# A change to a kernel

A Trainium2 kernel in Tile. Each change is traced through the code before it is run; then its result is given, and at the end why.

## The inputs

From the reference program:

~~~python
D_MODEL = 2048
BATCH = 1
SEQ = 256
DEPTH = 2
N_EVEN = (DEPTH + 1) // 2
N_ODD = DEPTH // 2
A_HEAD_DIM = 64
A_HEADS = D_MODEL // 128
A_KV_HEADS = A_HEADS // 8
A_WIDTH = A_HEADS * A_HEAD_DIM
A_KV_WIDTH = A_KV_HEADS * A_HEAD_DIM
WINDOW = 128
A_BLOCK = 128
ROPE_THETA = 10000.0
B_HEAD_DIM = 128
B_HEADS = (D_MODEL // 2) // B_HEAD_DIM
B_WIDTH = B_HEADS * B_HEAD_DIM
B_CHUNK = 16
LB_FLOOR = 1e-30
C_HEAD_DIM = 128
C_HEADS = D_MODEL // C_HEAD_DIM
C_WIDTH = C_HEADS * C_HEAD_DIM
C_BLOCK = 128
EVEN_SPLITS = [A_WIDTH, A_KV_WIDTH, A_KV_WIDTH, A_WIDTH, B_WIDTH, B_WIDTH, B_WIDTH, B_WIDTH]
EVEN_IN = sum(EVEN_SPLITS)
EVEN_MIX = A_WIDTH + B_WIDTH
ODD_IN = 4 * C_WIDTH
EPS = 1e-6
HEAD_DIM = 128
N_HEADS = D_MODEL // HEAD_DIM
BRANCH_WIDTH = N_HEADS * HEAD_DIM
DSWA_PATTERNS = ((128, 1), (512, 4), (2048, 16))
N_GROUPS = 3
DSWA_QBLOCK = 128
MOBA_BLOCK = 256
MOBA_TOPK = 3
MOBA_QCHUNK = 16
N_MIXERS = 2
N_A = (DEPTH + 1) // 2
N_B = DEPTH // 2
NEG = -1e30
def setup_inputs(seed=0):
    out = dict(first_inputs(seed))
    for name, value in second_inputs(seed + 1).items():
        if name != "x":
            out[name + "_2"] = value
    return out
def setup_inputs(seed=0):
    import zlib
    import numpy as np
    out = dict(_drawn_inputs(seed))
    spreads = {}
    factors = {'ln_even': 4.323,
     'q_norm_a': 8.0,
     'k_norm_a': 8.0,
     'sinks_a': 8.0,
     'g_norm_b': 6.285,
     'ln_odd': 5.235,
     'norm_w_2': 8.0,
     'mod_b_2': 5.685,
     'final_norm_w_2': 2.843}
    for name, (base, spread) in spreads.items():
        noise = np.random.default_rng([zlib.crc32(name.encode()), seed]).standard_normal(out[name].shape)
        drawn = base * np.exp(spread * noise) if base else spread * noise
        out[name] = __import__('jax').numpy.asarray(drawn.astype(out[name].dtype))
    for name, factor in factors.items():
        out[name] = (out[name] * factor).astype(out[name].dtype)
    return out
~~~

## The kernel

This version passes the check below. Parts that the changes do not touch are left out, as marked.

~~~python
from collections import deque
from contextlib import ExitStack
import numpy as np
import concourse.bass as bass
import concourse.tile as tile
from concourse import mybir
from concourse._compat import with_exitstack
F32 = mybir.dt.float32
F32R = mybir.dt.float32r
I32 = mybir.dt.int32
AF = mybir.ActivationFunctionType
ALU = mybir.AluOpType
AX = mybir.AxisListType
D = 2048
NT = 256
NKC = 16
EPS = 1e-6
NEG = -1e30
RAW_B, HI_B, LO_B = 4, 5, 4
PAGE_B, T2_B = 9, 10
C_ID, C_ONE, C_NONE, C_NU, C_LT, C_LE, C_LET, C_GTT, C_COS, C_SIN = (
    0, 128, 256, 384, 512, 640, 768, 896, 1024, 1088)
C_W = 1152
L_W = 1536
def _consts():
    i = np.arange(128)
    cp = np.zeros((128, C_W), np.float32)
    cp[:, C_ID:C_ID + 128] = np.eye(128)
    cp[:, C_ONE:C_ONE + 128] = 1.0
    cp[:, C_NONE:C_NONE + 128] = -1.0
    cp[:, C_NU:C_NU + 128] = -(i[:, None] > i[None, :]).astype(np.float32)
    cp[:, C_LT:C_LT + 128] = i[:, None] < i[None, :]
    cp[:, C_LE:C_LE + 128] = i[None, :] <= i[:, None]
    cp[:, C_LET:C_LET + 128] = i[:, None] <= i[None, :]
    cp[:, C_GTT:C_GTT + 128] = i[:, None] > i[None, :]
    half = 32
    inv = (1.0 / (np.float32(10000.0) ** (np.arange(half, dtype=np.float32) / np.float32(half))))
# ... lines 38 to 45 left out
        same = (i[:, None] // (2 * m)) == (i[None, :] // (2 * m))
# ... lines 47 to 58 left out
    def __init__(self):
        self.hi = [None] * 4
        self.lo = [None] * 4
class Chunk:
    def __init__(self, w, c0, n, mode="x", bm=False, done=None, done_b=None, kind="in"):
        self.w, self.c0, self.n, self.mode, self.bm = w, c0, n, mode, bm
        self.done, self.done_b, self.kind = done, done_b, kind
        self.ps = None
        self.pieces = []
        self.started = set()
class Raw:
    def __init__(self, kind, src, k, n):
        self.kind, self.src, self.k, self.n = kind, src, k, n
        self.t = None
        self.left = 0
class Piece:
    def __init__(self, raw, k0, nk, n, kc0):
        self.raw, self.k0, self.nk, self.n, self.kc0 = raw, k0, nk, n, kc0
        self.hi = self.lo = None
class ModUnit:
    def __init__(self, raw, part, col, kg, j):
        self.raw, self.part, self.col, self.kg, self.j = raw, part, col, kg, j
@with_exitstack
def two_stacks_kernel(ctx: ExitStack, tc: tile.TileContext, A, out, layers="EODM"):
    nc = tc.nc
    V, S, G, PE = nc.vector, nc.scalar, nc.gpsimd, nc.tensor
    P = lambda **k: ctx.enter_context(tc.tile_pool(**k))
    p_c = P(name="c", bufs=1)
    p_act = P(name="act", bufs=12)
    p_raw = P(name="raw", bufs=RAW_B)
    p_hi = P(name="whi", bufs=HI_B)
    p_lo = P(name="wlo", bufs=LO_B)
    p_pg = P(name="pg", bufs=PAGE_B)
    p_t2 = P(name="t2", bufs=T2_B)
    p_sm = P(name="sm", bufs=40)
    p_ps = P(name="ps", bufs=2, space=bass.MemoryType.PSUM)
    p_pb = P(name="pb", bufs=4, space=bass.MemoryType.PSUM)
    p_dr = P(name="dr", bufs=1, space=bass.MemoryType.DRAM)
    def page(n="pg"):
        return p_pg.tile([128, 1024], F32, tag="pg", name=n)
    def t2(n="t2"):
        return p_t2.tile([128, 512], F32, tag="t2", name=n)
    def sm(n="sm"):
        return p_sm.tile([128, 16], F32, tag="sm", name=n)
    def bank(n="bk"):
        return p_pb.tile([128, 512], F32, tag="b", name=n)
    def act32r(n):
        return p_act.tile([128, 4, 256], F32R, tag="a", name=n)
    def mm(o, l, r, start=True, stop=True, **k):
        PE.matmul(o, l, r, start=start, stop=stop, skip_group_check=True, **k)
    def tr(o, i):
        PE.transpose(o, i, ident)
    def act(o, i, f, **k):
        S.activation(o, i, f, **k)
    def tt(o, a, b, op):
        V.tensor_tensor(o, a, b, op=op)
    def ts(o, a, s1, s2, op0, op1=None):
        if op1 is None:
            V.tensor_scalar(o, a, s1, None, op0=op0)
        else:
            V.tensor_scalar(o, a, s1, s2, op0=op0, op1=op1)
    def stt(o, a, s, b, op0, op1):
        V.scalar_tensor_tensor(o, a, s, b, op0=op0, op1=op1)
    MUL, ADD, SUB, MAX, MIN = ALU.mult, ALU.add, ALU.subtract, ALU.max, ALU.min
    x = p_c.tile([128, 2, D], F32, name="x")
    cp = p_c.tile([128, C_W], F32, name="cp")
    mh = p_c.tile([128, 16], F32, name="mh")
    cs = p_c.tile([128, 16], F32, name="cs")
    x1 = p_c.tile([1, 128], F32, name="x1")
    ident = cp[:, C_ID:C_ID + 128]
    ones = cp[:, C_ONE:C_ONE + 128]
    pri, bg = deque(), deque()
    width = [2]
    def adv(g):
        try:
            next(g)
            return True
        except StopIteration:
            return False
    def pump(npri=1):
        for _ in range(npri):
            if pri and not adv(pri[0]):
                pri.popleft()
        for g in list(bg)[:width[0]]:
            if not adv(g):
                bg.remove(g)
    def flush_pri():
        while pri:
            if not adv(pri[0]):
                pri.popleft()
    def flush_until(cond, what):
        n = 0
        while not cond():
            pump()
            n += 1
            assert n < 4000, what
# ... lines 155 to 159 left out
    def dma_ahead(most=RAW_B):
        while raws and live_raw[0] < most:
            r = raws.popleft()
            r.t = p_raw.tile([128, 2048], F32, tag="r", name="raw")
            nc.sync.dma_start(r.t.rearrange("p (k n) -> p k n", n=r.n), r.src)
            live_raw[0] += 1
    def raw_done(r):
        r.left -= 1
        if r.left == 0:
            live_raw[0] -= 1
    def split_hi():
        while hi_ptr and n_hi[0] < HI_B and hi_ptr[0].raw.t is not None:
            p = hi_ptr.popleft()
            p.hi = p_hi.tile([128, 1024], F32R, tag="h", name="whi")
            act(p.hi, p.raw.t[:, p.k0 * p.n:(p.k0 + p.nk) * p.n], AF.Copy)
            n_hi[0] += 1
    def split_lo(maxmod=2):
        nm = 0
        while units:
            u = units[0]
            if u.raw.t is None:
                return
            if isinstance(u, ModUnit):
                if nm >= maxmod:
                    return
                nm += 1
                mod_unit(u)
            else:
                if n_lo[0] >= LO_B or u.hi is None:
                    return
                u.lo = p_lo.tile([128, 1024], F32R, tag="l", name="wlo")
                V.tensor_sub(u.lo, u.raw.t[:, u.k0 * u.n:(u.k0 + u.nk) * u.n], u.hi.bitcast(F32))
                n_lo[0] += 1
            units.popleft()
            raw_done(u.raw)
            dma_ahead()
    def ahead():
        split_hi()
        split_lo()
        dma_ahead()
        split_hi()
    def release(p):
        p.hi = p.lo = None
        n_hi[0] -= 1
        n_lo[0] -= 1
    mod_acc = {}
    mod_cols = {}
    mod_row = {}
    def mod_unit(u):
        key = (u.part, u.col)
        src = u.raw.t[:, u.j * 512:(u.j + 1) * 512]
        kc = u.kg * 4 + u.j
        if kc == 0:
            mod_acc[key] = t2("macc")
            ts(mod_acc[key], src, cs[:, 0:1], None, MUL)
        else:
            stt(mod_acc[key], src, cs[:, kc:kc + 1], mod_acc[key], MUL, ADD)
        if kc == NKC - 1:
            bg.appendleft(mod_fin(key))
    def mod_fin(key):
        part, col = key
        acc = mod_acc.pop(key)
        if col == 0:
            mod_cols[part] = sm("mcol")
        mc = mod_cols[part]
        yield
        yield
        bk = bank("mb")
        for j in range(4):
            mm(bk[:, j:j + 1], acc[:, j * 128:(j + 1) * 128], ones[:, 0:1])
        V.tensor_copy(mc[:, col * 4:col * 4 + 4], bk[:, 0:4])
        yield
        if col == 3:
            yield
            i, p = part
            bk = bank("mr")
            tr(bk[0:16, 0:128], mc[:, 0:16])
            r = t2("mrow")
            G.dma_start(r[0:16, 0:128], A["mod_b_2"][i, p * D:(p + 1) * D].rearrange("(a b) -> a b", b=128))
            if p == 1:
                G.dma_start(r[0:16, 128:256], A["norm_w_2"][i].rearrange("(a b) -> a b", b=128))
            tt(r[0:16, 0:128], r[0:16, 0:128], bk[0:16, 0:128], ADD)
            if p == 1:
                stt(r[0:16, 0:128], r[0:16, 0:128], 1.0, r[0:16, 128:256], ADD, MUL)
            dr = p_dr.tile([D], F32, name=f"mod{i}{p}")
            G.dma_start(dr.rearrange("(a b) -> a b", b=128), r[0:16, 0:128])
            mod_row[part] = dr
    def mod_units(parts):
        us = []
        for part in parts:
            i, p = part
            wv = A["mod_w_2"][i].rearrange("(p k) n -> p k n", k=16)
            for col in range(4):
                for kg in range(4):
                    c0 = p * D + col * 512
                    r = Raw("m", wv[:, kg * 4:kg * 4 + 4, c0:c0 + 512], 4, 512)
                    r.left = 4
                    for j in range(4):
                        us.append(ModUnit(r, part, col, kg, j))
        return us
    def silu_gen(ps, dst, after=None):
        a = dst
        act(a, ps, AF.Abs)
        yield
        act(a, a, AF.Exp, scale=-1.0)
        yield
        act(a, a, AF.Ln, bias=1.0)
        yield
        stt(a, ps, 0.0, a, MIN, SUB)
        yield
        act(a, a, AF.Exp)
        yield
        tt(a, a, ps, MUL)
        if after is not None:
            after()
    def silu2_gen(ps, dst):
        act(dst, ps, AF.Tanh, scale=0.5)
        yield
        stt(dst, dst, 1.0, ps, ADD, MUL)
    class Norm:
# ... lines 280 to 289 left out
        def prefetch(self, c0, n):
            t = t2("sb")
            G.dma_start(t[:, 0:n], self.s_src()[c0:c0 + n].partition_broadcast(128))
            self.sb[c0] = t
        def load_shift(self):
            if self.sh_src is not None:
                self.sh = [page("sh"), page("sh")]
                for k in range(2):
                    G.dma_start(self.sh[k], self.sh_src()[k * 1024:(k + 1) * 1024].partition_broadcast(128))
        def chunk(self, c0, n, bs, last=True):
            if self.ss is None:
                self.ss = sm("ss")
                V.memset(self.ss, 0.0)
            q = c0 // 512
            if self.xs[q] is None:
                self.xs[q] = p_act.tile([128, 2, 512], F32, tag="a", name="xs")
            o = c0 - q * 512
            for b in bs:
                j = t2("junk")
                act(j[:, 0:n], x[:, b, c0:c0 + n], AF.Square,
                    accum_out=self.ss[:, b * 8 + self.idx[b]:b * 8 + self.idx[b] + 1])
                self.idx[b] += 1
            sb = self.sb[c0]
            if len(bs) == 2:
                tt(self.xs[q][:, :, o:o + n], x[:, :, c0:c0 + n],
                   sb[:, None, 0:n].to_broadcast([128, 2, n]), MUL)
            else:
                b = bs[0]
                tt(self.xs[q][:, b, o:o + n], x[:, b, c0:c0 + n], sb[:, 0:n], MUL)
        def rstd(self, b):
            r = sm("rstd")
            V.tensor_reduce(r[:, 0:1], self.ss[:, b * 8:b * 8 + 8], axis=AX.X, op=ADD)
            ts(r[:, 0:1], r[:, 0:1], 1.0 / D, EPS, MUL, ADD)
            G.tensor_tensor(r[:, 1:2], r[:, 0:1], mh[:, 0:1], op=ALU.pow)
            self.r[b] = r[:, 1:2]
        def hq(self, b):
            self.h[b] = [page("h"), page("h")]
            for q in range(4):
                o = self.h[b][q // 2][:, (q % 2) * 512:(q % 2) * 512 + 512]
                if self.sh is not None:
                    stt(o, self.xs[q][:, b, :], self.r[b],
                        self.sh[q // 2][:, (q % 2) * 512:(q % 2) * 512 + 512], MUL, ADD)
                else:
                    ts(o, self.xs[q][:, b, :], self.r[b], None, MUL)
        def T(self, b, q, ht):
            if ht.hi[q] is None:
                ht.hi[q] = act32r("hhi")
                ht.lo[q] = act32r("hlo")
            src = self.h[b][q // 2]
            bk = bank("hT")
            for j in range(4):
                c = (q % 2) * 512 + j * 128
                tr(bk[:, j * 128:(j + 1) * 128], src[:, c:c + 128])
            bv = bk.rearrange("p (k t) -> p k t", k=4)
            hi = ht.hi[q][:, :, b * 128:(b + 1) * 128]
            act(hi, bv, AF.Copy)
            V.tensor_sub(ht.lo[q][:, :, b * 128:(b + 1) * 128], bv, hi.bitcast(F32))
    yt = [Act()]
    def yT_gen(pg, q, gate=None):
        Y = yt[0]
        yield
        while gate is not None and not gate():
            yield
        yield
        yv = pg.rearrange("p (b f) -> p b f", b=2)
        Y.hi[q] = hi = act32r("yhi")
        lo = act32r("ylo")
        for k2 in range(2):
            bk = bank("yT")
            for k in range(2):
                for b in range(2):
                    kc = k2 * 2 + k
                    tr(bk[:, (k * 2 + b) * 128:(k * 2 + b + 1) * 128], yv[:, b, kc * 128:(kc + 1) * 128])
            bv = bk.rearrange("p (k t) -> p k t", k=2)
            act(hi[:, k2 * 2:k2 * 2 + 2, :], bv, AF.Copy)
            V.tensor_sub(lo[:, k2 * 2:k2 * 2 + 2, :], bv, hi[:, k2 * 2:k2 * 2 + 2, :].bitcast(F32))
            yield
        Y.lo[q] = lo
    def v3(ps):
        return ps.rearrange("p (b f) -> p b f", b=2)
    def ev_T(ps, scale, dst):
        t = page("qk")
        act(t, ps, AF.Copy, scale=scale)
        tv = t.rearrange("p (b f) -> p b f", b=2)
        yield
        o = page("qkT")
        for k2 in range(2):
            bk = bank("qkT")
            for k in range(2):
                for b in range(2):
                    hh = k2 * 2 + k
                    tr(bk[:, (k * 2 + b) * 128:(k * 2 + b + 1) * 128], tv[:, b, hh * 128:(hh + 1) * 128])
            if k2 == 0:
                act(o[:, 0:512], bk, AF.Copy)
            else:
                V.tensor_copy(o[:, 512:1024], bk)
            yield
        dst.append(o.rearrange("p (h t) -> p h t", h=4))
    def ev_copy(ps, dst):
        t = page("v")
        act(t, ps, AF.Copy)
        dst.append(t.rearrange("p (b f) -> p b f", b=2))
        yield
    def ev_silu(ps, dst):
        t = page("sg")
        yield from silu_gen(ps, t)
        dst.append(t.rearrange("p (b f) -> p b f", b=2))
    def ev_silu2(ps, dst):
        t = page("sg")
        yield from silu2_gen(ps, t)
        dst.append(t.rearrange("p (b f) -> p b f", b=2))
    def layer_E():
        cl = p_c.tile([128, L_W], F32, tag="cl", name="cl")
        nc.sync.dma_start(cl, A["const_e"])
        W = A["w_in_even"][0]
        tb = p_pg.tile([128, 1024], F32, tag="pg", name="ropetab")
        ms = p_t2.tile([128, 512], F32, tag="t2", name="emisc")
        gn = ms[:, 0:128]
        qw, kw = ms[:, 128:192], ms[:, 192:256]
        sinkb = ms[:, 256:272]
        lb = ms[:, 272:280]
        lbt = ms[:, 280:288]
        colA = ms[:, 288:296]
        colC = ms[:, 296:304]
        colCA = ms[:, 304:312]
        col1 = ms[:, 312:320]
        colk = ms[:, 320:328]
        G.dma_start(qw, A["q_norm_a"][0].partition_broadcast(128))
        G.dma_start(kw, A["k_norm_a"][0].partition_broadcast(128))
        G.dma_start(sinkb, A["sinks_a"][0].partition_broadcast(128))
        G.dma_start(gn, A["g_norm_b"][0].partition_broadcast(128))
        G.dma_start(lbt, A["lower_bounds"][0].rearrange("(h p) -> p h", p=128))
        cos = cp[:, C_COS:C_COS + 64].rearrange("p (b f) -> p b f", b=2)
        sin = cp[:, C_SIN:C_SIN + 64].rearrange("p (b f) -> p b f", b=2)
        tabs = []
        def prepare():
            for k, (w, sc) in enumerate([(qw, 0.125), (kw, 1.0)]):
                Ct = tb[:, k * 256:k * 256 + 128].rearrange("p (b f) -> p b f", b=2)
                St = tb[:, k * 256 + 128:k * 256 + 256].rearrange("p (b f) -> p b f", b=2)
                w1 = w[:, None, 0:32].to_broadcast([128, 2, 32])
                w2 = w[:, None, 32:64].to_broadcast([128, 2, 32])
                stt(Ct[:, :, 0:32], cos, sc, w1, MUL, MUL)
                stt(Ct[:, :, 32:64], cos, sc, w2, MUL, MUL)
                stt(St[:, :, 0:32], sin, -sc, w2, MUL, MUL)
                stt(St[:, :, 32:64], sin, sc, w1, MUL, MUL)
                tabs.append((Ct, St))
            tt(lb, lbt, lbt, SUB)
            act(lb, lb, AF.Exp)
            V.reciprocal(colA, lb)
            tt(lb, lb, colA, MUL)
            tt(lb, lb, lb, SUB)
            ts(col1, lb, -1.0, 1.0, MUL, ADD)
            ts(colA, lb, 1e-30, None, MAX)
            tt(colk, lb, colA, SUB)
            act(colC, col1, AF.Ln)
            act(colA, colA, AF.Ln, scale=float(2.0 ** 60))
            ts(colA, colA, float(60 * np.log(2.0)), None, SUB)
            tt(colCA, colC, colA, SUB)
        st = {}
        def rope(src, H, tab, outp):
            Ct, St = tab
            n = H * 64
# ... lines 452 to 498 left out
        def ev_q(ps, c):
            aqr = page("aqr")
            yield from rope(v3(ps), 8, tabs[0], aqr.rearrange("p (b h d) -> p b h d", b=2, d=64))
            yield
            yield
            qT = page("aqT").rearrange("p (k t) -> p k t", k=4)
            av = aqr.rearrange("p (b f) -> p b f", b=2)
            for b in range(2):
                bk = bank("aqT")
                for k in range(4):
                    tr(bk[:, k * 128:(k + 1) * 128], av[:, b, k * 128:(k + 1) * 128])
                act(qT[:, :, b * 128:(b + 1) * 128], bk.rearrange("p (k t) -> p k t", k=4), AF.Copy)
                yield
            st["q", c] = qT
            st["y", c] = page("ya").rearrange("p (b f) -> p b f", b=2)
            st["ny", c] = 0
            for p in range(4):
                bg.append(pair(c, p))
        def ev_g(ps, c):
            t = page("ag")
            yield from silu_gen(ps, t)
            while st["ny", c] < 4:
                yield
            y = st.pop(("y", c)).rearrange("p b f -> p (b f)")
            tt(y, y, t, MUL)
            bg.appendleft(yT_gen(y, c, gate=late))
# ... lines 525 to 607 left out
        def ev_bq(ps, hf):
            t = page("bq")
            yield from silu_gen(ps, t)
            st["bq", hf] = t
            bg.append(levels(hf))
        def ev_bi(ps, hf):
            t = page("bi")
            act(t, ps, AF.Copy)
            st["bi", hf] = t.rearrange("p (b f) -> p b f", b=2)
            yield
# ... lines 618 to 623 left out
        def levels(hf):
# ... lines 625 to 639 left out
            def expo(l):
                m = 1 << l
                E = page("E")
                act(vw(E, m)[:, :, 1, :], vw(Pp, m)[:, :, 1, :], AF.Exp)
                act(vw(E, m)[:, :, 0, :], vw(Sp, m)[:, :, 0, :], AF.Exp)
                return E
# ... lines 646 to 670 left out
            E = expo(0)
# ... lines 672 to 674 left out
            for l in range(1, 8):
# ... lines 676 to 679 left out
                E = En
# ... lines 681 to 715 left out
            for b in range(2):
                tt(h4(os_[b]), h4(os_[b]), r2[:, b * 4:b * 4 + 4, None].to_broadcast([128, 4, 128]), MUL)
                tt(yv[:, b, :], os_[b], sg[:, b, :], MUL)
            bg.appendleft(yT_gen(y, 2 + hf, gate=None))
            yield
        ch = []
        c = lambda c0, n, f, mode="x", bm=False: ch.append(Chunk(W, c0, n, mode, bm, done=f))
        c(1024, 256, lambda ps: pri.append(ev_kv(ps)), bm=True)
        for k in range(2):
            c(3328 + 512 * k, 512, lambda ps, k=k: pri.append(ev_f(ps, k)), "w")
            c(2304 + 512 * k, 512, lambda ps, k=k: pri.append(ev_bq(ps, k)), "w")
            c(4352 + 512 * k, 512, lambda ps, k=k: pri.append(ev_bi(ps, k)))
            c(5376 + 512 * k, 512, lambda ps, k=k: pri.append(ev_bg(ps, k)))
        for k in range(2):
            c(512 * k, 512, lambda ps, k=k: pri.append(ev_q(ps, k)))
        for k in range(2):
            c(1280 + 512 * k, 512, lambda ps, k=k: pri.append(ev_g(ps, k)))
        return ch, None
    def layer_O():
        W = A["w_in_odd"][0]
        def head(st, h):
            qT, kT, v, sg, y = st["q"][0], st["k"][0], st["v"][0], st["g"], st["y"]
            z = bank("z")
            mm(z[:, 0:256], kT[:, h, 0:128], qT[:, h, :])
            mm(z[:, 256:384], kT[:, h, 128:256], qT[:, h, 128:256])
            a = t2("oa")[:, 0:384]
            z = z[:, 0:384]
            act(a, z, AF.Abs)
            act(a, a, AF.Exp, scale=-1.0)
            act(a, a, AF.Ln, bias=1.0)
            yield
            nl = t2("onl")[:, 0:384]
            ls = t2("ols")[:, 0:384]
            stt(nl, z, 0.0, a, MAX, ADD)
            stt(ls, z, 0.0, a, MIN, SUB)
            dg = lambda t: t.rearrange("p (a b) -> p a b", b=128)[:, 0:3:2, :]
            lt = cp[:, None, C_LT:C_LT + 128].to_broadcast([128, 2, 128])
            tt(dg(nl), dg(nl), lt, MUL)
            yield
            yield
            rc = bank("rc")
            nu, no = cp[:, C_NU:C_NU + 128], cp[:, C_NONE:C_NONE + 128]
            mm(rc[:, 0:256], nu, nl[:, 0:256], stop=False)
            mm(rc[:, 128:256], no, nl[:, 256:384], start=False)
            mm(rc[:, 256:384], nu, nl[:, 256:384], start=False)
            tt(ls, ls, rc[:, 0:384], ADD)
            act(ls, ls, AF.Exp)
            yield
            tt(dg(ls), dg(ls), lt, MUL)
            yield
            yield
            while not st["g"]:
                yield
            o = bank("oO")
            vh = lambda b: v[:, b, h * 128:(h + 1) * 128]
            mm(o[:, 0:128], ls[:, 0:128], vh(0))
            mm(o[:, 128:256], ls[:, 128:256], vh(0), stop=False)
            mm(o[:, 128:256], ls[:, 256:384], vh(1), start=False)
            tt(y[:, :, h * 128:(h + 1) * 128], o[:, 0:256].rearrange("p (b f) -> p b f", b=2),
               st["g"][0][:, :, h * 128:(h + 1) * 128], MUL)
            st["n"] += 1
            if st["n"] == 4:
                bg.appendleft(yT_gen(st["yp"], st["i"], gate=late if st["i"] >= 2 else None))
                st.clear()
            yield
        def start(st):
            st["yp"] = page("yO")
            st["y"] = st["yp"].rearrange("p (b f) -> p b f", b=2)
            for h in range(4):
                bg.append(head(st, h))
        def then(gen, f):
            yield from gen
            f()
        ch = []
        for g in range(4):
            st = {"q": [], "k": [], "v": [], "g": [], "n": 0, "i": g}
            add512(ch, W, g * 512, g == 0,
                   lambda ps, st=st: pri.append(ev_T(ps, 128.0 ** -0.5, st["q"])))
            add512(ch, W, 2048 + g * 512, False, lambda ps, st=st: pri.append(ev_T(ps, 1.0, st["k"])))
            add512(ch, W, 4096 + g * 512, False,
                   lambda ps, st=st: pri.append(then(ev_copy(ps, st["v"]), lambda: start(st))))
            add512(ch, W, 6144 + g * 512, False, lambda ps, st=st: pri.append(ev_silu(ps, st["g"])))
        return ch, None
    def add512(ch, W, c0, first, f):
        if not first:
            ch.append(Chunk(W, c0, 512, "x", False, done=f))
            return
        ch.append(Chunk(W, c0, 256, "x", True, done=lambda ps: None))
        a = ch[-1]
        ch.append(Chunk(W, c0 + 256, 256, "x", False, done=f))
        ch[-1].join = a
    def layer_DM(which):
        W = A["a_w_in_2"][0] if which == "D" else A["b_w_in_2"][0]
        NG = 3 if which == "D" else 1
        cl_h = []
        def setup():
            if which == "D" or "D" not in layers:
                t = p_c.tile([128, L_W], F32, tag="cl", name="cld")
                nc.sync.dma_start(t, A["const_d"])
                cl_h.append(t)
                dm_const[:] = [t]
            else:
                cl_h.append(dm_const[0])
        def head(st, tri, g, h):
            hg = st["i"] * 4 + h
            slope = float(2.0 ** (-8.0 * (hg + 1) / 16))
            qT, kT, v = tri["q"][0], tri["k"][0], tri["v"][0]
            dm = cl_h[0][:, (g if which == "D" else 3) * 384:(g if which == "D" else 3) * 384 + 384]
            sp = bank("s")
            mm(sp[:, 0:128], qT[:, h, 0:128], kT[:, h, 0:128])
            mm(sp[:, 128:384], qT[:, h, 128:256], kT[:, h, :])
            s = t2("sD")
            stt(s[:, 0:384], dm, -slope, sp[:, 0:384], MUL, ADD)
            yield
            m = sm("mD")
            V.tensor_reduce(m[:, 0:1], s[:, 0:128], axis=AX.X, op=MAX, negate=True)
            V.tensor_reduce(m[:, 1:2], s[:, 128:384], axis=AX.X, op=MAX, negate=True)
# ... lines 833 to 841 left out
            if g > 0:
                tt(mo[:, 2:4], mo[:, 2:4], m[:, 4:6], MUL)
                tt(m[:, 2:4], m[:, 2:4], mo[:, 2:4], ADD)
            pb = bank("pT")
            for k in range(3):
                tr(pb[:, k * 128:(k + 1) * 128], s[:, k * 128:(k + 1) * 128])
            pT = t2("pTD")
            act(pT[:, 0:384], pb[:, 0:384], AF.Copy)
            yield
            yield
            last = g == NG - 1
            if last:
                while not st["z"]:
                    yield
            o = bank("oD")
            vh = lambda b: v[:, b, h * 128:(h + 1) * 128]
            mm(o[:, 0:128], pT[:, 0:128], vh(0))
            mm(o[:, 128:256], pT[:, 128:256], vh(0), stop=False)
            mm(o[:, 128:256], pT[:, 256:384], vh(1), start=False)
            orun = st["o"][:, :, h * 128:(h + 1) * 128]
            ov = o[:, 0:256].rearrange("p (b f) -> p b f", b=2)
            if last:
                ts(m[:, 6:8], m[:, 2:4], 2.0, None, MUL)
                V.reciprocal(m[:, 8:10], m[:, 6:8])
            if g == 0 and not last:
                act(orun, ov, AF.Copy)
            elif g > 0:
                for b in range(2):
                    stt(orun[:, b, :], orun[:, b, :], m[:, 4 + b:5 + b], ov[:, b, :], MUL, ADD)
            if last:
                src = ov if NG == 1 else orun
                for b in range(2):
                    stt(orun[:, b, :], src[:, b, :], m[:, 8 + b:9 + b],
                        st["z"][0][:, b, h * 128:(h + 1) * 128], MUL, MUL)
                st["n"] += 1
                if st["n"] == 4:
                    bg.appendleft(yT_gen(st["yp"], st["i"], gate=late if st["i"] >= 2 else None))
                    st.clear()
            else:
                st["m", h] = m
            tri["n"] += 1
            if tri["n"] == 4:
                tri.clear()
            yield
        def start(st, tri, g):
            if g == 0:
                st["yp"] = page("yD")
                st["o"] = st["yp"].rearrange("p (b f) -> p b f", b=2)
            for h in range(4):
                bg.append(head(st, tri, g, h))
        def then(gen, f):
            yield from gen
            f()
        ch = []
        for i in range(4):
            st = {"z": [], "n": 0, "i": i}
            for g in range(NG):
                tri = {"q": [], "k": [], "v": [], "n": 0}
                b0 = g * 3 * D + i * 512
                add512(ch, W, b0, i == 0 and g == 0,
                       lambda ps, tri=tri: pri.append(ev_T(ps, 128.0 ** -0.5, tri["q"])))
                add512(ch, W, b0 + D, False, lambda ps, tri=tri: pri.append(ev_T(ps, 1.0, tri["k"])))
                add512(ch, W, b0 + 2 * D, False,
                       lambda ps, tri=tri, st=st, g=g: pri.append(
                           then(ev_copy(ps, tri["v"]), lambda: start(st, tri, g))))
            add512(ch, W, 3 * NG * D + i * 512, False, lambda ps, st=st: pri.append(ev_silu2(ps, st["z"])))
        return ch, setup
    dm_const = []
    late_flag = [False]
    def late():
        return late_flag[0]
    def out_chunks(w, gate, nxt):
        ch = []
        for c0, n in ((0, 512), (512, 512), (1024, 512), (1536, 256), (1792, 256)):
            bm = c0 == 1792
            def evac(ps, bs, c0=c0, n=n, bm=bm):
                pv = v3(ps)[:, :, 0:n]
                gb = gates.pop(c0) if gate is not None and bs[-1] == 1 else gates.get(c0)
                if gate is not None:
                    if len(bs) == 2:
                        tmp = page("gx").rearrange("p (b f) -> p b f", b=2)[:, :, 0:n]
                        tt(tmp, pv, gb[:, None, 0:n].to_broadcast([128, 2, n]), MUL)
                        yield
# ... lines 925 to 948 left out
                def done_b(ps, b, evac=evac):
                    flush_pri()
                    for _ in evac(ps, [b]):
                        pass
# ... lines 953 to 960 left out
    def store(nn, b):
        ov = out[0].rearrange("(b p) f -> p b f", p=128)
        for q in range(4):
            o = t2("fo")
            ts(o, nn.xs[q][:, b, :], nn.r[b], None, MUL)
            nc.sync.dma_start(ov[:, b, q * 512:(q + 1) * 512], o)
# ... lines 967 to 990 left out
    with tc.manual_schedule():
# ... lines 992 to 994 left out
        def load_x(b):
            for k in range(2):
                nc.sync.dma_start(x[:, b, k * 1024:(k + 1) * 1024], xv[:, b, k * 1024:(k + 1) * 1024])
# ... lines 998 to 1026 left out
        def silu_c():
            G.dma_start(cs, A["c_2"][0].rearrange("(p k) -> p k", k=16))
            yield
            e1, e2 = sm("c1"), sm("c2")
            act(e1, cs, AF.Abs)
            act(e1, e1, AF.Exp, scale=-1.0)
            act(e1, e1, AF.Ln, bias=1.0)
            yield
            stt(e2, cs, 0.0, e1, MIN, SUB)
            act(e2, e2, AF.Exp)
            yield
            tt(cs, cs, e2, MUL)
        norm = norms[0]
        lnr = [page("lnr"), page("lnr")]
        for k in range(2):
            S.dma_start(lnr[k][0:1, :], norm.s_src()[k * 1024:(k + 1) * 1024].unsqueeze(0))
        load_x(0)
        nc.sync.dma_start(cp, A["const_p"])
        dma_ahead(1)
        load_x(1)
        dma_ahead()
        V.memset(x1, 1.0)
        for q in range(4):
            norm.sb[q * 512] = bk = bank("lnb")
            mm(bk, x1, lnr[q // 2][0:1, (q % 2) * 512:(q % 2) * 512 + 512])
        for b in range(2):
            for c0 in range(0, D, 512):
                norm.chunk(c0, 512, [b])
            norm.rstd(b)
            norm.hq(b)
            if b == 0:
                split_hi()
                split_lo()
        norm.sb.clear()
        del lnr
        def mm_step(c, p, bs, act_, kcs=None):
            flush_until(lambda: (split_hi(), split_lo(), dma_ahead(), p.lo is not None)[-1], "split")
            if c.ps is None:
                while len(pri) > 1 and getattr(c, "join", None) is None:
                    pump()
                c.ps = c.join.ps if getattr(c, "join", None) is not None else \
                    p_ps.tile([128, 1024], F32, tag="m", name="ps")
                c.off = 256 if getattr(c, "join", None) is not None else 0
            hi = p.hi.rearrange("p (k n) -> p k n", n=p.n)
            lo = p.lo.rearrange("p (k n) -> p k n", n=p.n)
            for k in range(p.nk):
                kc = p.kc0 + k
                ah, al = act_.hi[kc // 4][:, kc % 4, :], act_.lo[kc // 4][:, kc % 4, :]
                if c.mode == "x":
                    pv = c.ps.rearrange("p (b f) -> p b f", b=2)
                    for b in bs:
                        o = pv[:, b, c.off:c.off + c.n]
                        w = slice(b * 128, (b + 1) * 128)
                        st_ = kc == c.k_first
                        mm(o, ah[:, w], hi[:, k, :], start=st_, stop=False)
                        mm(o, ah[:, w], lo[:, k, :], start=False, stop=False)
                        mm(o, al[:, w], hi[:, k, :], start=False, stop=kc == c.k_last)
                else:
                    pv = c.ps.rearrange("p (f t) -> p f t", f=4)
                    for f in range(4):
                        w = slice(f * 128, (f + 1) * 128)
                        st_ = kc == c.k_first and f % 2 == 0
                        mm(pv[:, f, :], hi[:, k, w], ah, start=st_, stop=False)
                        mm(pv[:, f, :], hi[:, k, w], al, start=False, stop=False)
                        mm(pv[:, f, :], lo[:, k, w], ah, start=False, stop=kc == c.k_last)
        for li, (l, ch, setup, oc, po) in enumerate(plans):
            norm, nxt = norms[li], norms[li + 1]
            width[0] = 3 if l == "E" else 2
            yt[0] = Act()
            late_flag[0] = False
            if setup is not None:
                setup()
            for ci, c in enumerate(ch):
                if c.bm:
                    ht = norm.ht
                    if li == 0:
                        for q in range(3):
                            norm.T(0, q, ht)
                    hooks = {(0, 0): [(0, 3)], (0, 3): [(1, 0)], (1, 0): [(1, 1)], (1, 1): [(1, 2)], (1, 2): [(1, 3)]}
                    for b in range(2):
                        for j, p in enumerate(c.pieces):
                            for tb_, tq in hooks.get((b, j), []):
                                norm.T(tb_, tq, ht)
                            mm_step(c, p, [b], ht)
                            if b == 1:
                                release(p)
                            ahead()
                            pump()
                    norm.h.clear()
                    norm.sh = None
                    norm.xs = None
                else:
                    for j, p in enumerate(c.pieces):
                        mm_step(c, p, [0, 1], ht)
# ... lines 1121 to 1144 left out
            def need(q):
                flush_until(lambda: yt[0].lo[q] is not None, f"y{q}")
# ... lines 1147 to 1187 left out
_INS = ['x', 'ln_even', 'w_in_even', 'q_norm_a', 'k_norm_a', 'sinks_a', 'lower_bounds', 'g_norm_b', 'w_out_even',
        'ln_odd', 'w_in_odd', 'w_out_odd', 'c_2', 'norm_w_2', 'mod_w_2', 'mod_b_2', 'a_w_in_2', 'a_w_out_2',
        'b_w_in_2', 'b_w_out_2', 'final_norm_w_2']
def kernel(**inputs):
# ... lines 1192 to 1197 left out
    src = {n: np.ascontiguousarray(inputs[n]) for n in _INS}
    src["const_p"], src["const_e"], src["const_d"] = _consts()
    for name, a in src.items():
        arrays[f"in_{name}_dram"] = a
        aps[name] = nc.dram_tensor(f"in_{name}_dram", a.shape, _mybir.dt.from_np(a.dtype), kind="ExternalInput").ap()
    o = nc.dram_tensor("out_0_dram", (1, NT, D), F32, kind="ExternalOutput").ap()
# ... lines 1204 to 1208 left out
~~~

## The check

Each version is built for the chip and then run in the instruction-level simulator with its race detector on. The run must end, and the outputs must be finite and agree with the reference within bounds. A version can fail by a data race, a semaphore race, a deadlock, NaN or inf, wrong values, a read of memory that it has not written, or a refusal by the build. The simulator fills memory that was never written with NaN and refuses most reads of bytes that still belong to an earlier tile. Tile gives a tile its slot at its first write; tiles of one tag take their slots in the order in which the code first writes them, while other ready work may be reordered; a deadlock over slots is found when the kernel is built. The race detector takes semaphore waits and drains, with what follows from them, as order. Queue order serves between TensorE's matmuls and transposes, except in the row-tile case below; on another engine it does not order a compute instruction's write after an earlier compute instruction's read, whatever the distance. It also counts as data races, when nothing orders them, two engines on one PSUM bank and 32-partition quadrant, reads included; two matmuls from different row tiles of one tiling mode into one bank and quadrant; and two Pool instructions in which different Q7 cores both read or both write the same 16 partitions, the cores being counted from each operand's start partition. A wait on an engine's compute instruction covers its earlier compute instructions. Most reads of SBUF or PSUM bytes last written under another tensor's name are refused, padding included.

## Change 1, to the kernel above

~~~diff
--- before.py
+++ after.py
@@ -17,7 +17,7 @@
 EPS = 1e-6
 NEG = -1e30
 RAW_B, HI_B, LO_B = 4, 5, 4
-PAGE_B, T2_B = 9, 10
+PAGE_B, T2_B = 10, 10
 C_ID, C_ONE, C_NONE, C_NU, C_LT, C_LE, C_LET, C_GTT, C_COS, C_SIN = (
     0, 128, 256, 384, 512, 640, 768, 896, 1024, 1088)
 C_W = 1152
@@ -96,8 +96,8 @@
     p_dr = P(name="dr", bufs=1, space=bass.MemoryType.DRAM)
     def page(n="pg"):
         return p_pg.tile([128, 1024], F32, tag="pg", name=n)
-    def t2(n="t2"):
-        return p_t2.tile([128, 512], F32, tag="t2", name=n)
+    def t2(n="t2", dt=F32):
+        return p_t2.tile([128, 512], dt, tag="t2", name=n)
     def sm(n="sm"):
         return p_sm.tile([128, 16], F32, tag="sm", name=n)
     def bank(n="bk"):
@@ -125,6 +125,7 @@
     mh = p_c.tile([128, 16], F32, name="mh")
     cs = p_c.tile([128, 16], F32, name="cs")
     x1 = p_c.tile([1, 128], F32, name="x1")
+    cr = p_c.tile([128, 2], F32R, name="cr")
     ident = cp[:, C_ID:C_ID + 128]
     ones = cp[:, C_ONE:C_ONE + 128]
     pri, bg = deque(), deque()
@@ -203,7 +204,6 @@
         n_hi[0] -= 1
         n_lo[0] -= 1
     mod_acc = {}
-    mod_cols = {}
     mod_row = {}
     def mod_unit(u):
         key = (u.part, u.col)
@@ -217,33 +217,32 @@
         if kc == NKC - 1:
             bg.appendleft(mod_fin(key))
     def mod_fin(key):
-        part, col = key
+        (i, p), col = key
         acc = mod_acc.pop(key)
+        c0 = p * D + col * 512
+        r = t2("mrow")
+        G.dma_start(r[0:1, :], A["mod_b_2"][i, c0:c0 + 512].unsqueeze(0))
+        nw = None
+        if p == 1:
+            nw = t2("mnw")
+            G.dma_start(nw[0:1, :], A["norm_w_2"][i, col * 512:(col + 1) * 512].unsqueeze(0))
+        hi, lo = t2("mhi", F32R), t2("mlo", F32R)
+        yield
+        act(hi, acc, AF.Copy)
+        yield
+        V.tensor_sub(lo, acc, hi.bitcast(F32))
+        yield
+        yield
+        bk = bank("mb")
+        mm(bk[0:1, :], cr[:, 0:1], hi, stop=False)
+        mm(bk[0:1, :], cr[:, 0:1], lo, start=False)
+        tt(r[0:1, :], r[0:1, :], bk[0:1, :], ADD)
+        if p == 1:
+            yield
+            stt(r[0:1, :], r[0:1, :], 1.0, nw[0:1, :], ADD, MUL)
         if col == 0:
-            mod_cols[part] = sm("mcol")
-        mc = mod_cols[part]
-        yield
-        yield
-        bk = bank("mb")
-        for j in range(4):
-            mm(bk[:, j:j + 1], acc[:, j * 128:(j + 1) * 128], ones[:, 0:1])
-        V.tensor_copy(mc[:, col * 4:col * 4 + 4], bk[:, 0:4])
-        yield
-        if col == 3:
-            yield
-            i, p = part
-            bk = bank("mr")
-            tr(bk[0:16, 0:128], mc[:, 0:16])
-            r = t2("mrow")
-            G.dma_start(r[0:16, 0:128], A["mod_b_2"][i, p * D:(p + 1) * D].rearrange("(a b) -> a b", b=128))
-            if p == 1:
-                G.dma_start(r[0:16, 128:256], A["norm_w_2"][i].rearrange("(a b) -> a b", b=128))
-            tt(r[0:16, 0:128], r[0:16, 0:128], bk[0:16, 0:128], ADD)
-            if p == 1:
-                stt(r[0:16, 0:128], r[0:16, 0:128], 1.0, r[0:16, 128:256], ADD, MUL)
-            dr = p_dr.tile([D], F32, name=f"mod{i}{p}")
-            G.dma_start(dr.rearrange("(a b) -> a b", b=128), r[0:16, 0:128])
-            mod_row[part] = dr
+            mod_row[i, p] = p_dr.tile([D], F32, name=f"mod{i}{p}")
+        G.dma_start(mod_row[i, p][col * 512:(col + 1) * 512].unsqueeze(0), r[0:1, :])
     def mod_units(parts):
         us = []
         for part in parts:
@@ -365,42 +364,43 @@
             V.tensor_sub(lo[:, k2 * 2:k2 * 2 + 2, :], bv, hi[:, k2 * 2:k2 * 2 + 2, :].bitcast(F32))
             yield
         Y.lo[q] = lo
+    def yS_gen(pg, q, gate=None):
+        Y = yt[0]
+        yield
+        while gate is not None and not gate():
+            yield
+        Y.hi[q] = hi = act32r("yhi")
+        lo = act32r("ylo")
+        src = pg.rearrange("p (k t) -> p k t", k=4)
+        act(hi, src, AF.Copy)
+        yield
+        V.tensor_sub(lo, src, hi.bitcast(F32))
+        Y.lo[q] = lo
     def v3(ps):
         return ps.rearrange("p (b f) -> p b f", b=2)
     def ev_T(ps, scale, dst):
-        t = page("qk")
+        t = page("qkT")
         act(t, ps, AF.Copy, scale=scale)
-        tv = t.rearrange("p (b f) -> p b f", b=2)
-        yield
-        o = page("qkT")
-        for k2 in range(2):
-            bk = bank("qkT")
-            for k in range(2):
-                for b in range(2):
-                    hh = k2 * 2 + k
-                    tr(bk[:, (k * 2 + b) * 128:(k * 2 + b + 1) * 128], tv[:, b, hh * 128:(hh + 1) * 128])
-            if k2 == 0:
-                act(o[:, 0:512], bk, AF.Copy)
-            else:
-                V.tensor_copy(o[:, 512:1024], bk)
-            yield
-        dst.append(o.rearrange("p (h t) -> p h t", h=4))
+        dst.append(t.rearrange("p (h t) -> p h t", h=4))
+        yield
     def ev_copy(ps, dst):
         t = page("v")
         act(t, ps, AF.Copy)
         dst.append(t.rearrange("p (b f) -> p b f", b=2))
         yield
-    def ev_silu(ps, dst):
+    def then(gen, f):
+        yield from gen
+        f()
+    def ev_silu(ps, dst, view):
         t = page("sg")
         yield from silu_gen(ps, t)
-        dst.append(t.rearrange("p (b f) -> p b f", b=2))
-    def ev_silu2(ps, dst):
+        dst.append(t.rearrange(view, h=4))
+    def ev_silu2(ps, dst, view):
         t = page("sg")
         yield from silu2_gen(ps, t)
-        dst.append(t.rearrange("p (b f) -> p b f", b=2))
+        dst.append(view(t))
     def layer_E():
         cl = p_c.tile([128, L_W], F32, tag="cl", name="cl")
-        nc.sync.dma_start(cl, A["const_e"])
         W = A["w_in_even"][0]
         tb = p_pg.tile([128, 1024], F32, tag="pg", name="ropetab")
         ms = p_t2.tile([128, 512], F32, tag="t2", name="emisc")
@@ -414,14 +414,16 @@
         colCA = ms[:, 304:312]
         col1 = ms[:, 312:320]
         colk = ms[:, 320:328]
-        G.dma_start(qw, A["q_norm_a"][0].partition_broadcast(128))
-        G.dma_start(kw, A["k_norm_a"][0].partition_broadcast(128))
-        G.dma_start(sinkb, A["sinks_a"][0].partition_broadcast(128))
-        G.dma_start(gn, A["g_norm_b"][0].partition_broadcast(128))
-        G.dma_start(lbt, A["lower_bounds"][0].rearrange("(h p) -> p h", p=128))
         cos = cp[:, C_COS:C_COS + 64].rearrange("p (b f) -> p b f", b=2)
         sin = cp[:, C_SIN:C_SIN + 64].rearrange("p (b f) -> p b f", b=2)
         tabs = []
+        def load():
+            nc.sync.dma_start(cl, A["const_e"])
+            G.dma_start(qw, A["q_norm_a"][0].partition_broadcast(128))
+            G.dma_start(kw, A["k_norm_a"][0].partition_broadcast(128))
+            G.dma_start(sinkb, A["sinks_a"][0].partition_broadcast(128))
+            G.dma_start(gn, A["g_norm_b"][0].partition_broadcast(128))
+            G.dma_start(lbt, A["lower_bounds"][0].rearrange("(h p) -> p h", p=128))
         def prepare():
             for k, (w, sc) in enumerate([(qw, 0.125), (kw, 1.0)]):
                 Ct = tb[:, k * 256:k * 256 + 128].rearrange("p (b f) -> p b f", b=2)
@@ -730,7 +732,7 @@
             c(512 * k, 512, lambda ps, k=k: pri.append(ev_q(ps, k)))
         for k in range(2):
             c(1280 + 512 * k, 512, lambda ps, k=k: pri.append(ev_g(ps, k)))
-        return ch, None
+        return ch, load
     def layer_O():
         W = A["w_in_odd"][0]
         def head(st, h):
@@ -768,37 +770,32 @@
                 yield
             o = bank("oO")
             vh = lambda b: v[:, b, h * 128:(h + 1) * 128]
-            mm(o[:, 0:128], ls[:, 0:128], vh(0))
-            mm(o[:, 128:256], ls[:, 128:256], vh(0), stop=False)
-            mm(o[:, 128:256], ls[:, 256:384], vh(1), start=False)
-            tt(y[:, :, h * 128:(h + 1) * 128], o[:, 0:256].rearrange("p (b f) -> p b f", b=2),
-               st["g"][0][:, :, h * 128:(h + 1) * 128], MUL)
+            mm(o[:, 0:256], vh(0), ls[:, 0:256], stop=False)
+            mm(o[:, 128:256], vh(1), ls[:, 256:384], start=False)
+            tt(y[:, h, :], o[:, 0:256], st["g"][0][:, h, :], MUL)
             st["n"] += 1
             if st["n"] == 4:
-                bg.appendleft(yT_gen(st["yp"], st["i"], gate=late if st["i"] >= 2 else None))
+                bg.appendleft(yS_gen(st["yp"], st["i"], gate=late if st["i"] >= 2 else None))
                 st.clear()
             yield
         def start(st):
             st["yp"] = page("yO")
-            st["y"] = st["yp"].rearrange("p (b f) -> p b f", b=2)
+            st["y"] = st["yp"].rearrange("p (h t) -> p h t", h=4)
             for h in range(4):
                 bg.append(head(st, h))
-        def then(gen, f):
-            yield from gen
-            f()
         ch = []
         for g in range(4):
             st = {"q": [], "k": [], "v": [], "g": [], "n": 0, "i": g}
-            add512(ch, W, g * 512, g == 0,
-                   lambda ps, st=st: pri.append(ev_T(ps, 128.0 ** -0.5, st["q"])))
-            add512(ch, W, 2048 + g * 512, False, lambda ps, st=st: pri.append(ev_T(ps, 1.0, st["k"])))
-            add512(ch, W, 4096 + g * 512, False,
-                   lambda ps, st=st: pri.append(then(ev_copy(ps, st["v"]), lambda: start(st))))
-            add512(ch, W, 6144 + g * 512, False, lambda ps, st=st: pri.append(ev_silu(ps, st["g"])))
+            add512(ch, W, 4096 + g * 512, g == 0, lambda ps, st=st: pri.append(ev_copy(ps, st["v"])))
+            add512(ch, W, g * 512, False, lambda ps, st=st: pri.append(ev_T(ps, 128.0 ** -0.5, st["q"])), "w")
+            add512(ch, W, 2048 + g * 512, False,
+                   lambda ps, st=st: pri.append(then(ev_T(ps, 1.0, st["k"]), lambda: start(st))), "w")
+            add512(ch, W, 6144 + g * 512, False, lambda ps, st=st: pri.append(ev_silu(ps, st["g"], "p (h t) -> p h t")),
+                   "w")
         return ch, None
-    def add512(ch, W, c0, first, f):
+    def add512(ch, W, c0, first, f, mode="x"):
         if not first:
-            ch.append(Chunk(W, c0, 512, "x", False, done=f))
+            ch.append(Chunk(W, c0, 512, mode, False, done=f))
             return
         ch.append(Chunk(W, c0, 256, "x", True, done=lambda ps: None))
         a = ch[-1]
@@ -807,6 +804,7 @@
     def layer_DM(which):
         W = A["a_w_in_2"][0] if which == "D" else A["b_w_in_2"][0]
         NG = 3 if which == "D" else 1
+        view = lambda a: a.rearrange("p (b f) -> p b f", b=2) if NG == 3 else a.rearrange("p (h t) -> p h t", h=4)
         cl_h = []
         def setup():
             if which == "D" or "D" not in layers:
@@ -842,6 +840,13 @@
             if g > 0:
                 tt(mo[:, 2:4], mo[:, 2:4], m[:, 4:6], MUL)
                 tt(m[:, 2:4], m[:, 2:4], mo[:, 2:4], ADD)
+            if NG == 1:
+                ts(m[:, 6:8], m[:, 2:4], 2.0, None, MUL)
+                V.reciprocal(m[:, 8:10], m[:, 6:8])
+                ts(s[:, 0:128], s[:, 0:128], m[:, 8:9], None, MUL)
+                ts(s[:, 128:384], s[:, 128:384], m[:, 9:10], None, MUL)
+                yield
+                yield
             pb = bank("pT")
             for k in range(3):
                 tr(pb[:, k * 128:(k + 1) * 128], s[:, k * 128:(k + 1) * 128])
@@ -855,6 +860,16 @@
                     yield
             o = bank("oD")
             vh = lambda b: v[:, b, h * 128:(h + 1) * 128]
+            if NG == 1:
+                mm(o[:, 0:256], vh(0), pT[:, 0:256], stop=False)
+                mm(o[:, 128:256], vh(1), pT[:, 256:384], start=False)
+                tt(st["o"][:, h, :], o[:, 0:256], st["z"][0][:, h, :], MUL)
+                st["n"] += 1
+                if st["n"] == 4:
+                    bg.appendleft(yS_gen(st["yp"], st["i"], gate=late if st["i"] >= 2 else None))
+                    st.clear()
+                    tri.clear()
+                return
             mm(o[:, 0:128], pT[:, 0:128], vh(0))
             mm(o[:, 128:256], pT[:, 128:256], vh(0), stop=False)
             mm(o[:, 128:256], pT[:, 256:384], vh(1), start=False)
@@ -863,15 +878,14 @@
             if last:
                 ts(m[:, 6:8], m[:, 2:4], 2.0, None, MUL)
                 V.reciprocal(m[:, 8:10], m[:, 6:8])
-            if g == 0 and not last:
+            if g == 0:
                 act(orun, ov, AF.Copy)
-            elif g > 0:
+            else:
                 for b in range(2):
                     stt(orun[:, b, :], orun[:, b, :], m[:, 4 + b:5 + b], ov[:, b, :], MUL, ADD)
             if last:
-                src = ov if NG == 1 else orun
                 for b in range(2):
-                    stt(orun[:, b, :], src[:, b, :], m[:, 8 + b:9 + b],
+                    stt(orun[:, b, :], orun[:, b, :], m[:, 8 + b:9 + b],
                         st["z"][0][:, b, h * 128:(h + 1) * 128], MUL, MUL)
                 st["n"] += 1
                 if st["n"] == 4:
@@ -886,25 +900,24 @@
         def start(st, tri, g):
             if g == 0:
                 st["yp"] = page("yD")
-                st["o"] = st["yp"].rearrange("p (b f) -> p b f", b=2)
+                st["o"] = view(st["yp"])
             for h in range(4):
                 bg.append(head(st, tri, g, h))
-        def then(gen, f):
-            yield from gen
-            f()
         ch = []
         for i in range(4):
             st = {"z": [], "n": 0, "i": i}
             for g in range(NG):
                 tri = {"q": [], "k": [], "v": [], "n": 0}
                 b0 = g * 3 * D + i * 512
-                add512(ch, W, b0, i == 0 and g == 0,
-                       lambda ps, tri=tri: pri.append(ev_T(ps, 128.0 ** -0.5, tri["q"])))
-                add512(ch, W, b0 + D, False, lambda ps, tri=tri: pri.append(ev_T(ps, 1.0, tri["k"])))
-                add512(ch, W, b0 + 2 * D, False,
+                add512(ch, W, b0 + 2 * D, i == 0 and g == 0,
+                       lambda ps, tri=tri: pri.append(ev_copy(ps, tri["v"])))
+                add512(ch, W, b0, False,
+                       lambda ps, tri=tri: pri.append(ev_T(ps, 128.0 ** -0.5, tri["q"])), "w")
+                add512(ch, W, b0 + D, False,
                        lambda ps, tri=tri, st=st, g=g: pri.append(
-                           then(ev_copy(ps, tri["v"]), lambda: start(st, tri, g))))
-            add512(ch, W, 3 * NG * D + i * 512, False, lambda ps, st=st: pri.append(ev_silu2(ps, st["z"])))
+                           then(ev_T(ps, 1.0, tri["k"]), lambda: start(st, tri, g))), "w")
+            add512(ch, W, 3 * NG * D + i * 512, False, lambda ps, st=st: pri.append(ev_silu2(ps, st["z"], view)),
+                   "x" if NG == 3 else "w")
         return ch, setup
     dm_const = []
     late_flag = [False]
@@ -1040,25 +1053,23 @@
         lnr = [page("lnr"), page("lnr")]
         for k in range(2):
             S.dma_start(lnr[k][0:1, :], norm.s_src()[k * 1024:(k + 1) * 1024].unsqueeze(0))
+        V.memset(x1, 1.0)
         load_x(0)
         nc.sync.dma_start(cp, A["const_p"])
-        dma_ahead(1)
+        dma_ahead(2)
         load_x(1)
         dma_ahead()
-        V.memset(x1, 1.0)
+        act(cr, cp[:, C_ONE:C_ONE + 2], AF.Copy)
         for q in range(4):
             norm.sb[q * 512] = bk = bank("lnb")
             mm(bk, x1, lnr[q // 2][0:1, (q % 2) * 512:(q % 2) * 512 + 512])
-        for b in range(2):
+        del lnr, bk
+        def norm_x(b):
             for c0 in range(0, D, 512):
                 norm.chunk(c0, 512, [b])
             norm.rstd(b)
             norm.hq(b)
-            if b == 0:
-                split_hi()
-                split_lo()
-        norm.sb.clear()
-        del lnr
+        norm_x(0)
         def mm_step(c, p, bs, act_, kcs=None):
             flush_until(lambda: (split_hi(), split_lo(), dma_ahead(), p.lo is not None)[-1], "split")
             if c.ps is None:
@@ -1102,6 +1113,9 @@
                     if li == 0:
                         for q in range(3):
                             norm.T(0, q, ht)
+                            ahead()
+                        norm_x(1)
+                        norm.sb.clear()
                     hooks = {(0, 0): [(0, 3)], (0, 3): [(1, 0)], (1, 0): [(1, 1)], (1, 1): [(1, 2)], (1, 2): [(1, 3)]}
                     for b in range(2):
                         for j, p in enumerate(c.pieces):
~~~

### Trace

1. Hunks in order:
 - `PAGE_B` goes from 9 to 10, one more 4096-byte page.
 - `t2` takes a dtype. `cr` is new, [128, 2] F32R in `p_c`. `mod_cols` goes.
 - `mod_fin` is rewritten: tiles `mrow`, `mnw`, `mhi`, `mlo`, one bank `mb`, and a row of 512 written to `mod{i}{p}` per column block.
 - `yS_gen` is new, `ev_T` loses its transposes, and `then` moves outward.
 - The `layer_E` loads move into `load`, returned as setup.
 - `layer_O` and layer M produce y as (h t). Chunks q, k, g and M's z become mode "w", and v comes first.
 - The startup hunk moves `x1`'s memset, raises `dma_ahead(1)` to 2, fills `cr`, and defines `norm_x`, called only for b=0.
 - The last hunk calls `norm_x(1)` and `norm.sb.clear()` after three `norm.T` calls.

2. Space, in bytes per partition.
 - `x` 16384, `cp` 4608, `mh` and `cs` 128, `x1` 512, `cl` 6144: 27776.
 - `act` 49152, `raw` 32768, `whi` 20480, `wlo` 16384: 118784, running total 146560.
 - pages 40960, `t2` 20480, `sm` 2560: 210560. `cr` adds 8, or 32 if padded.
 - The limit is about 208 KiB, so about 2,200 bytes remain over the printed tiles. Whether the left-out lines allocate more in `p_c` is not shown.

3. `mod_fin`. `hi` is an F32R copy of `acc`, and `lo` is `acc - hi`. Both products use `cr[:, 0:1]` of ones, giving column sums over 128 partitions in `bk[0:1, 0:512]`, one bank. The first matmul has start=True over all 512 columns and the second adds. For p=1, col=3, `c0` is 2048+1536=3584, the norm slice is 1536:2048, and the DRAM slice is 1536:2048. Four blocks fill D exactly. `cr` is written by `act(cr, cp[:, C_ONE:C_ONE + 2], AF.Copy)` after `cp`'s DMA is issued, before any mod product. Values are right.

4. Does `mod_fin` overload the ten `t2` slots? At the subtraction it holds `acc`, `mrow`, `mnw`, `mhi`, `mlo`, five tiles, and a new `macc` may be open. A layer O head peaks at three tiles and leaves two. Prefetched `sb` tiles are governed partly by left-out lines. The total cannot be formed, so this remains a possible squeeze, not a demonstrated one.

5. Orientation in layer O. Mode "w" writes `pv[:, f, :]` with features on partitions and 256 tokens free, with f the head, so the copied page viewed "(h t)" is already qT. For the output, `mm(o[:, 0:256], vh(0), ls[:, 0:256])` has contraction over key block 0: columns 0:128 are queries of block 0 and 128:256 queries of block 1. The second matmul adds key block 1 into 128:256 from `ls[:, 256:384]`. The result is [d, t], and `y[:, h, :]` and `st["g"][0][:, h, :]` match it. `yS_gen` then has head h as chunk k of group q, the same order `yT_gen` produced. This closes.

6. Layer M. `s` has queries on partitions, so scaling `s[:, 0:128]` by `m[:, 8:9]` and `s[:, 128:384]` by `m[:, 9:10]` normalises rows before the transpose. The factor 2 for the half-silu is retained by `ts(..., 2.0)`. `last` is true at g=0, so `z` is awaited. `return` ends the generator, and `adv` handles that. With NG=3 the removed conditions were redundant: g=0 is never last.

7. `load` in `layer_E`. It runs through `if setup is not None: setup()` before the chunk loop. The callers of `prepare` are in left-out lines. The chunk callbacks run after setup; nothing printed reads `ms` before.

8. Startup PSUM. `p_pb` has bufs=4 under the single tag "b". The loop `for q in range(4): norm.sb[q * 512] = bk = bank("lnb")` writes q=0,1,2,3 and takes all four. `p_ps` takes 2 tiles of two banks each, so the eight banks are full. Who reads the four? `chunk` does, by `sb = self.sb[c0]` and `tt(self.xs[q][:, b, o:o + n], x[:, b, c0:c0 + n], sb[:, 0:n], MUL)`, once for each b. Formerly both b values ran and `norm.sb.clear()` followed before any `norm.T`, so the first `hT` bank found all old reads issued.

9. The same sequence now. `norm_x(0)` reads all four for b=0. Then the first bm chunk at li=0 runs `norm.T(0, 0, ht)`, whose `bk = bank("hT")` is a fifth tile of tag "b". Its first write is the transpose into `bk[:, 0:128]`. It needs the slot of the q=0 `lnb`, still to be read by `norm.chunk(0, 512, [1])` in `norm_x(1)`, which the code issues only after T(0,0), T(0,1) and T(0,2). The handles stay in `norm.sb` until the clear after that. `del lnr, bk` drops one name only; the dictionary still holds the tile.

10. Can something break the wait? `T` also issues `V.tensor_sub(ht.lo[q]..., bv, ...)`, which needs the transposes. VectorE is an in-order queue by the Trainium skill's "PSUM — Partial Sum Buffer". The releasing `tt` for b=1 is on VectorE, behind that subtraction. So PE waits for the slot, VectorE waits for PE, and the release sits behind VectorE's wait. The cycle opens only if the b=1 multiplies are moved ahead of the subtraction; they depend on nothing in `hT`. The body stands in `with tc.manual_schedule():`, whose name indicates written order, though its definition is not printed.

11. Weighing. Values in the mod, O and M rewrites hold. The `t2` pressure is only possible. The fifth bank with four unread `lnb` tiles comes first, at the first transpose of the run, and in written order has no exit. Forecast: the build finds a slot deadlock on tag "b". The remaining doubt is a scheduler that pulls the b=1 reads forward.

Verdict before the run: it deadlocks (chance of passing: 22 in 100).

### Result

The version deadlocked.

~~~text
DeadlockException: Deadlock detected!
Tile hT_163 (needed by I-164, InstMatmult from kernel.py::110) is waiting for a slot of tag 'b' of pool 'pb' (bufs=4); all of that tag's slots are held by lnb_119, lnb_121, lnb_123, lnb_125.
Tile raw_184 (needed by I-185, InstDMACopy from kernel.py::165) is waiting for a slot of tag 'r' of pool 'raw' (bufs=4); all of that tag's slots are held by raw_108, raw_110, raw_114, raw_116.
If the tiles on a line above must be live at the same time, raise bufs= for their tag or give some of them another tag.
  line 1218, in kernel: with _tile.TileContext(nc) as tc:
~~~

## Trying a fix

Steps 8 to 10 found it: hT_163 is the fifth tile of tag 'b', and lnb_119, lnb_121, lnb_123 and lnb_125 await norm_x(1). The raw_184 line likely follows, its splits being queued behind. SBUF copies free the banks and keep the new order.

~~~diff
--- before.py
+++ after.py
@@ -1062,6 +1062,8 @@
         act(cr, cp[:, C_ONE:C_ONE + 2], AF.Copy)
         for q in range(4):
-            norm.sb[q * 512] = bk = bank("lnb")
+            bk = bank("lnb")
             mm(bk, x1, lnr[q // 2][0:1, (q % 2) * 512:(q % 2) * 512 + 512])
+            norm.sb[q * 512] = t2("sb")
+            act(norm.sb[q * 512], bk, AF.Copy)
         del lnr, bk
         def norm_x(b):
~~~

Each lnb bank is read only by its copy, issued before any norm.T, so hT finds a slot without norm_x(1). Four t2 slots stay held until their b=1 reads in norm_x(1); with emisc that is five of ten, leaving five for junk and any open macc. SBUF grows by nothing. The main risk is a fault hidden so far: five t2 tiles in mod_fin, or a left-out reader that takes mod_row as complete after column block 0. Chance of passing: 69 in 100.

The patched version passed the check.

The run confirms that copies in `t2` tiles end the wait on tag `b` and that ten `t2` slots suffice; it was not run on a chip. The feared left-out reader of `mod_row` did not fail this check. The patch cures the fault and keeps `norm_x(1)` behind the three transposes, giving up four `t2` slots until their b=1 reads in `norm_x(1)` and adding four ScalarE copies. Moving `norm_x(1)` and the clear ahead of `norm.T`, as in the passing kernel, would also end the wait, but it takes back that part of the change; it was not run.

## Why change 1 failed

The rule is the check's: a tile gets its slot at its first write, and tiles of one tag are first written in code order. A slot whose last reader stands behind that write, on an in-order engine that waits for the write, is not freed where that engine keeps written order, as under `manual_schedule()` here.

The passing kernel was safe because both b passes preceded every `norm.T`.

On a chip. The build stops while the instructions are being ordered, so no program exists and nothing reaches a chip.

The trace in hindsight. The forecast was right, and steps 8 to 10 decided it. Recounts agree: 210560 bytes before `cr`, about 2,300 below the limit of about 208 KiB, and four plus four banks make eight. Step 10 guessed from the name that `manual_schedule()` keeps written order; the result settles that no reordering opened the cycle. The `t2` doubt of step 4 did not stop the patched version, which carries the same `mod_fin` and four more `t2` tiles at startup. Steps 2 and 7 rested partly on left-out lines, and the pass covers both. Step 11 calls the four `lnb` tiles unread; by step 9 each had been read for b=0 and awaited only its read for b=1. The trace did not follow the raw slots of the message's second line; the patch leaves `RAW_B` alone and passes, so that wait needed no cure of its own.

To carry over. When a change moves the last readers of long-lived tiles behind new work, count the slots of that tag still awaiting a reader at each new tile's first write, and check whether the releasing instruction sits, on an in-order engine, behind that write or behind an instruction that waits for it.
